# A change to a kernel

A Trainium2 kernel in Tile. Each change is traced through the code before it is run; then its result is given, and at the end why.

## The inputs

From the reference program:

~~~python
D_MODEL = 1024
BATCH = 1
SEQ = 512
DEPTH = 1
ATT_HEADS = 8
ATT_HEAD_DIM = 64
ATT_WIDTH = ATT_HEADS * ATT_HEAD_DIM
ATT_PATTERNS = ((128, 1), (512, 4), (2048, 16))
ATT_BLOCK = 128
SSD_HEADS = 8
SSD_HEAD_DIM = 64
SSD_WIDTH = SSD_HEADS * SSD_HEAD_DIM
SSD_GROUPS = 2
SSD_STATE = 128
SSD_CHUNK = 128
SSD_CONV_CH = SSD_WIDTH + 2 * SSD_GROUPS * SSD_STATE
DT_MIN = 0.001
DT_MAX = 0.1
LRU_WIDTH = 512
LRU_BLOCKS = 8
LRU_BLOCK_W = LRU_WIDTH // LRU_BLOCKS
LRU_C = 8.0
CONV_WIDTH = 4
D_MIX = ATT_WIDTH + SSD_WIDTH + LRU_WIDTH
IN_COLS = 3 * ATT_WIDTH + SSD_WIDTH + SSD_CONV_CH + SSD_HEADS + 2 * LRU_WIDTH
D_FF = ((8 * D_MODEL + 3 * 256 - 1) // (3 * 256)) * 256
NORM_EPS = 1e-6
SSD_NORM_EPS = 1e-5
DEPTH_2 = 2
NSA_HEADS = 8
NSA_HEAD_DIM = 64
NSA_KV_HEADS = 2
NSA_GROUP = NSA_HEADS // NSA_KV_HEADS
NSA_WIDTH = NSA_HEADS * NSA_HEAD_DIM
KV_WIDTH = NSA_KV_HEADS * NSA_HEAD_DIM
CMP_LEN = 32
CMP_STRIDE = 16
CMP_HIDDEN = 256
SLC_LEN = 64
SLC_TOPN = 16
def setup_inputs(seed=0):
    out = dict(first_inputs(seed))
    for name, value in second_inputs(seed + 1).items():
        if name != "x":
            out[name + "_2"] = value
    return out
def setup_inputs(seed=0):
    import zlib
    import numpy as np
    out = dict(_drawn_inputs(seed))
    spreads = {}
    factors = {'lru_ba': 8.0,
     'lru_bx': 8.0,
     'ffn1_pre_g_2': 2.844,
     'ffn1_post_g_2': 4.019,
     'nsa_out_g_2': 3.546,
     'ret_gn_g_2': 6.197,
     'mix_post_g_2': 3.093,
     'xa_pre_g_2': 3.572,
     'xa_post_g_2': 3.376,
     'ffn2_pre_g_2': 5.334,
     'ffn2_post_g_2': 7.38}
    for name, (base, spread) in spreads.items():
        noise = np.random.default_rng([zlib.crc32(name.encode()), seed]).standard_normal(out[name].shape)
        drawn = base * np.exp(spread * noise) if base else spread * noise
        out[name] = __import__('jax').numpy.asarray(drawn.astype(out[name].dtype))
    for name, factor in factors.items():
        out[name] = (out[name] * factor).astype(out[name].dtype)
    return out
~~~

## The kernel

This version passes the check below. Parts that the changes do not touch are left out, as marked.

~~~python
import math
from contextlib import ExitStack
import numpy as np
import concourse.bass as bass
import concourse.tile as tile
from concourse import mybir
from concourse._compat import with_exitstack
class Buf:
    def __init__(self, S, cls, shape, dt, slots=None, tile=None):
        self.S, self.cls, self.shape, self.dt = S, cls, shape, dt
        self.tile, self.slot = tile, None
        self.acc = []
        self.users = 0
        self.idx = None
        self.end = 0.0
        self.bytes = shape[1] * 4
    def __getitem__(self, key):
        return Ref(self, 0, self.shape[0], 0, self.shape[1])[key]
    @property
    def all(self):
        return Ref(self, 0, self.shape[0], 0, self.shape[1])
class Ref:
    def __init__(self, buf, p0, p1, c0, c1, fn=None, dt=None):
        self.buf, self.p0, self.p1, self.c0, self.c1, self.fn, self.dt = buf, p0, p1, c0, c1, fn, dt
    @property
    def rects(self):
        return ((self.p0, self.p1, self.c0, self.c1),)
    def __getitem__(self, key):
        a, b = key
        p0, p1, _ = a.indices(self.p1 - self.p0)
        c0, c1, _ = b.indices(self.c1 - self.c0)
        return Ref(self.buf, self.p0 + p0, self.p0 + p1, self.c0 + c0, self.c0 + c1, self.fn, self.dt)
    def f(self, fn):
        return Ref(self.buf, self.p0, self.p1, self.c0, self.c1, fn, self.dt)
    def as_(self, dt):
        return Ref(self.buf, self.p0, self.p1, self.c0, self.c1, self.fn, dt)
    @property
    def n(self):
        return self.c1 - self.c0
    def ap(self):
        a = self.buf.tile[self.p0:self.p1, self.c0:self.c1]
        if self.dt is not None and self.dt != self.buf.dt:
            a = a.bitcast(self.dt)
        return self.fn(a) if self.fn is not None else a
class MRef(Ref):
    def __init__(self, buf, places, w, c0, c1, fn, dt=None):
        super().__init__(buf, 0, 128, c0, c1, fn, dt)
        self.places, self.w = places, w
    @property
    def rects(self):
        return tuple((0, 128, c, c + self.w) for c in self.places)
    def as_(self, dt):
        return MRef(self.buf, self.places, self.w, self.c0, self.c1, self.fn, dt)
class Op:
    __slots__ = ("eng", "cost", "emit", "deps", "kids", "left", "allocs", "bufs", "idx", "prio", "ready", "end",
                 "tail", "acctab")
PSUM_CLS = ("D", "E", "S", "S5", "O", "C", "Z")
class Sched:
    LAT = {"PE": 197.0, "ACT": 142.0, "DVE": 128.0, "POOL": 60.0, "SP": 2000.0}
    SAME = {"PE": 0.0, "ACT": 143.0, "DVE": 127.0, "POOL": 60.0, "SP": 0.0}
    def __init__(self, nc, classes, banks, reserve):
        self.nc = nc
        self.ops, self.bufs = [], []
        self.classes, self.banks, self.reserve = classes, banks, reserve
        self.base = 0
    def buf(self, cls, shape, dt):
        b = Buf(self, cls, shape, dt)
        return b
    def op(self, eng, cost, emit, reads, writes, prio=None, after=None):
        o = Op()
        o.eng, o.cost, o.emit = eng, cost, emit
        o.idx = len(self.ops)
        o.prio = (o.idx if prio is None else prio) + self.base
        o.deps, o.kids, o.allocs, o.bufs = {}, [], [], []
        for refs, w in ((reads, False), (writes, True)):
            for r in refs:
                b = r.buf
                if b not in o.bufs:
                    o.bufs.append(b)
                for (x0, x1, y0, y1) in r.rects:
                    for (p0, p1, c0, c1, other, ow) in b.acc:
                        if (w or ow) and other is not o and p0 < x1 and x0 < p1 and c0 < y1 and y0 < c1:
                            o.deps[other] = max(o.deps.get(other, 0), 1 if ow and not w else 0)
        for refs, w in ((reads, False), (writes, True)):
            for r in refs:
                b = r.buf
                for (x0, x1, y0, y1) in r.rects:
                    if w:
                        b.acc = [x for x in b.acc if x[4] is o or not (
                            x0 <= x[0] and x[1] <= x1 and y0 <= x[2] and x[3] <= y1)]
                    b.acc.append((x0, x1, y0, y1, o, w))
        for b in o.bufs:
            b.users += 1
            if b.cls is not None and b.idx is None:
                b.idx = o.idx
                self.bufs.append(b)
        if after is not None:
            o.deps.setdefault(after, 0)
        for d in o.deps:
            d.kids.append(o)
        o.left = len(o.deps)
        o.ready = 0.0
        o.end = 0.0
        self.ops.append(o)
        return o
    def run(self):
        import collections
        engines = ("PE", "ACT", "DVE", "POOL", "SP")
        free_t = dict.fromkeys(engines, 0.0)
        dma_t = 0.0
        ready = {e: [] for e in engines}
        for o in self.ops:
            if not o.left:
                ready[o.eng].append(o)
        slots = {c: [[0.0, i, True] for i in range(n)] for c, n in self.classes.items()}
        bank_free = [[0.0, True] for _ in range(8)]
        pend_bank = [collections.deque() for _ in range(8)]
        pend_cls = {c: collections.deque() for c in self.classes}
# ... lines 119 to 124 left out
        order = []
        dirty = dict.fromkeys(engines, True)
        best = dict.fromkeys(engines)
        left = len(self.ops)
        def place(o):
            t, found, taken = 0.0, [], set()
            o.allocs = [b for b in o.bufs if b.slot is None and b.cls is not None]
            for b in o.allocs:
                if b.cls in self.banks:
                    c = None
                    for k in self.banks[b.cls]:
                        if bank_free[k][1] and ("b", k) not in taken and pend_bank[k] and (
                                pend_bank[k][0] is b or all(x in o.allocs for x in list(pend_bank[k])[:list(pend_bank[k]).index(b)])):
                            if c is None or bank_free[k][0] < bank_free[c][0]:
                                c = k
                    if c is None:
# ... lines 141 to 144 left out
                else:
                    q = pend_cls[b.cls]
                    fr = [s for s in slots[b.cls] if s[2] and (b.cls, s[1]) not in taken]
                    if not fr:
                        return None
                    if q[0] is not b and not (len(o.allocs) > 1 and q[0] in o.allocs) and len(fr) <= self.reserve.get(b.cls, 10 ** 9):
                        return None
                    s = min(fr, key=lambda s: (s[0], s[1]))
# ... lines 153 to 156 left out
        while left:
            pick = None
            for e in engines:
                if dirty[e]:
                    dirty[e] = False
                    best[e] = None
                    now = free_t[e]
                    cand = ready[e]
                    if e == "SP" and cand:
                        cand = [min(cand, key=lambda o: o.prio)]
                    bk = None
                    for o in cand:
                        if bk is not None and bk[0] <= now and o.prio > bk[1]:
                            continue
                        p = place(o)
# ... lines 172 to 174 left out
                        key = (st, o.prio)
                        if bk is None or key < bk:
                            bk = key
                            best[e] = (st, o, p[1])
                b = best[e]
                if b is not None and (pick is None or b[0] < pick[0]):
                    pick = b
            if pick is None:
# ... lines 183 to 186 left out
                for c, q in pend_cls.items():
                    if q:
                        msg.append(f"{c}: {sum(s[2] for s in slots[c])} free, head {q[0].idx}")
                msg.append(str([(k, x[1], pend_bank[k][0].idx if pend_bank[k] else None) for k, x in enumerate(bank_free)]))
                live = [b for b in self.bufs if b.slot is not None and b.users and b.cls == "cell"]
                msg.append("live " + str([(b.idx, b.users) for b in live]))
                raise RuntimeError("no operation can go: " + "; ".join(msg))
            st, o, found = pick
            e = o.eng
            ready[e].remove(o)
            for b, k in found:
                b.slot = k
                if b.cls in self.banks:
                    bank_free[k][1] = False
                    for kk in self.banks[b.cls]:
                        pend_bank[kk].remove(b)
                else:
                    for s in slots[b.cls]:
                        if s[1] == k:
                            s[2] = False
                    pend_cls[b.cls].remove(b)
            if e == "SP":
                free_t[e] = st + 60.0
                dma_t = max(dma_t, st) + o.cost
                o.end = dma_t
            else:
                o.end = st + o.cost
                free_t[e] = o.end
            order.append((o, st))
            for b in o.bufs:
                b.users -= 1
                b.end = max(b.end, o.end + self.LAT[e])
                if not b.users and b.cls is not None:
                    if b.cls in self.banks:
                        bank_free[b.slot] = [b.end, True]
                    else:
                        for s in slots[b.cls]:
                            if s[1] == b.slot:
                                s[0], s[2] = b.end, True
                    for x in engines:
                        dirty[x] = True
            if found:
                for x in engines:
                    dirty[x] = True
            dirty[e] = True
            for kid in o.kids:
                raw = kid.deps[o]
                lat = (self.SAME[e] if raw else 0.0) if kid.eng == e else self.LAT[e]
                kid.ready = max(kid.ready, o.end + lat)
                kid.left -= 1
                if not kid.left:
                    ready[kid.eng].append(kid)
                    dirty[kid.eng] = True
            left -= 1
        self.est = max(o.end for o, _ in order)
        return order
F32 = mybir.dt.float32
F32R = mybir.dt.float32r
I32 = mybir.dt.int32
AF = mybir.ActivationFunctionType
OP = mybir.AluOpType
AX = mybir.AxisListType
T = 512
TB = 4
DM = 1024
KD = 8
NF = 22
BIG = 1.0e30
C_ID, C_TRI, C_ONE, C_CMPM, C_KDEC = 0, 128, 256, 384, 512
C_CMPB, C_DEC, C_QDEC = 0, 1024, 1536
V_SCW, V_SCB, V_LCW, V_LCB, V_LBA, V_LBX, V_LAM, V_NSA, V_PE = 0, 32, 40, 56, 60, 64, 68, 72, 80
V_N = 144
class Opd:
    def __init__(self, hi, lo):
        self.h, self.l = hi, lo
    def hi(self, k, a, b):
        r = self.h[k]
        return r[:, a:b]
    def lo(self, k, a, b):
        r = self.l[k]
        return r[:, a:b]
class Prog:
    def __init__(self, nc, S, A, pools):
        self.nc, self.S, self.A = nc, S, A
        self.turn = 0
    @staticmethod
    def ps(r):
        return r.buf.cls in PSUM_CLS
    def cell(self, dt=F32, cols=512):
        return self.S.buf("cell", [128, cols], dt)
    def bank(self, cls):
        return self.S.buf(cls, [128, 512], F32)
    def tiny(self, n=16):
        return self.S.buf("tiny", [128, 32], F32)
    def dma(self, dst, src, lag=None):
        nc = self.nc
        cost = (dst.p1 - dst.p0) * dst.n * 4 / 300.0
        after = self.S.ops[-lag] if lag and lag < len(self.S.ops) else None
        return self.S.op("SP", cost, lambda: nc.sync.dma_start(dst.ap(), src), [], [dst], after=after)
    def store(self, dst, src):
        nc = self.nc
        cost = (src.p1 - src.p0) * src.n * 4 / 300.0
        return self.S.op("SP", cost, lambda: nc.sync.dma_start(dst, src.ap()), [src], [])
    def pe(self, mms, prio=None, claim=None):
        nc = self.nc
        cost, rd, wr = 0.0, [], []
        for m in mms:
            if len(m) == 2:
                cost += max(m[0].n, m[1].n) / 1.2 + 2.5
                ins = (m[1],)
            else:
                n = m[0].n
                if m[1].dt == F32R or (m[1].dt is None and m[1].buf.dt == F32R):
                    cost += max(n / 2.4, m[1].n / 1.2) + 2.5
                else:
                    cost += 2 * (max(n, m[1].n) / 1.2 + 2.5)
                ins = (m[1], m[2])
            for r in ins:
                if r not in rd:
                    rd.append(r)
            if m[0] not in wr:
                wr.append(m[0])
        if claim is not None and any(len(m) > 2 and m[3] for m in mms):
            wr.append(claim)
        ident = self.ident
        def emit():
            cache = {}
            def ap(r):
                if id(r) not in cache:
                    cache[id(r)] = r.ap()
                return cache[id(r)]
            for m in mms:
                if len(m) == 2:
                    k = m[1].p1 - m[1].p0
                    p0 = m[1].p0
                    nc.tensor.transpose(ap(m[0]), ap(m[1]), ident[p0:p0 + k, p0:p0 + k].ap())
                else:
                    nc.tensor.matmul(ap(m[0]), ap(m[1]), ap(m[2]), start=m[3], stop=m[4],
                                     skip_group_check=True)
        return self.S.op("PE", cost, emit, rd, wr, prio)
    def act(self, out, in_, func, scale=1.0, bias=None, accum=None, n=None):
        nc = self.nc
        n = n or out.n
        cost = (51.0 if self.ps(in_) else 93.0) + n / 1.2
        rd, wr = [in_], [out]
        for s in (scale, bias):
            if isinstance(s, Ref):
                cost += 93.0
                rd.append(s)
        if accum is not None:
            cost += 93.0
            wr.append(accum)
        def emit():
            kw = {}
            if bias is not None:
                kw["bias"] = bias.ap() if isinstance(bias, Ref) else bias
            if accum is not None:
                kw["accum_out"] = accum.ap()
            nc.scalar.activation(out.ap(), in_.ap(), func, scale=scale.ap() if isinstance(scale, Ref) else scale, **kw)
        return self.S.op("ACT", cost, emit, rd, wr)
    def copy(self, out, in_, scale=1.0):
        return self.act(out, in_, AF.Copy, scale=scale)
    def _dve(self, cost, emit, rd, wr, eng="DVE"):
        return self.S.op(eng, cost, emit, rd, wr)
    def tt(self, out, a, b, op, n=None):
        nc = self.nc
        n = n or out.n
        return self._dve(68 + n / 0.96, lambda: nc.vector.tensor_tensor(out.ap(), a.ap(), b.ap(), op=op), [a, b], [out])
    def ptt(self, out, a, b, op, n=None):
        nc = self.nc
        n = n or out.n
        return self.S.op("POOL", 150 + 2.1 * n, lambda: nc.gpsimd.tensor_tensor(out.ap(), a.ap(), b.ap(), op=op), [a, b], [out])
    def ts(self, out, a, s1, op0, s2=None, op1=None, n=None):
        nc = self.nc
        n = n or out.n
        fast = not self.ps(a) and not self.ps(out)
        cost = 68 + n / (1.92 if fast else 0.96)
        rd = [a]
        for s in (s1, s2):
            if isinstance(s, Ref):
                rd.append(s)
                cost += 61.0
        def emit():
            v1 = s1.ap() if isinstance(s1, Ref) else s1
            v2 = s2.ap() if isinstance(s2, Ref) else s2
            if op1 is None:
                nc.vector.tensor_scalar(out.ap(), a.ap(), v1, None, op0=op0)
            else:
                nc.vector.tensor_scalar(out.ap(), a.ap(), v1, v2, op0=op0, op1=op1)
        return self._dve(cost, emit, rd, [out])
    def stt(self, out, a, s, b, op0, op1, n=None):
        nc = self.nc
        n = n or out.n
        rd = [a, b] + ([s] if isinstance(s, Ref) else [])
        cost = 68 + n / 0.96 + (61 if isinstance(s, Ref) else 0)
        return self._dve(cost, lambda: nc.vector.scalar_tensor_tensor(
            out.ap(), a.ap(), s.ap() if isinstance(s, Ref) else s, b.ap(), op0=op0, op1=op1), rd, [out])
    def addmin(self, out, a, b, acc):
        nc = self.nc
        return self._dve(76 + out.n / 0.96, lambda: nc.vector.tensor_tensor_reduce(
            out.ap(), a.ap(), b.ap(), 1.0, 3.0e38, op0=OP.add, op1=OP.min, accum_out=acc.ap()), [a, b], [out, acc])
    def red(self, out, a, op, n=None):
        nc = self.nc
        return self._dve(68 + (n or a.n) / 0.96, lambda: nc.vector.tensor_reduce(
            out.ap(), a.ap(), axis=AX.X, op=op), [a], [out])
    def recip(self, out, a):
        nc = self.nc
        return self._dve(68 + 8 * out.n / 0.96, lambda: nc.vector.reciprocal(out.ap(), a.ap()), [a], [out])
    def scan(self, out, a, b):
        nc = self.nc
        return self._dve(68 + out.n / 0.96, lambda: nc.vector.tensor_tensor_scan(
            out.ap(), a.ap(), b.ap(), 0.0, op0=OP.mult, op1=OP.add), [a, b], [out])
    def memset(self, out, v, also=()):
        nc = self.nc
        return self._dve(20 + out.n / 0.96, lambda: nc.vector.memset(out.ap(), v), list(also), [out])
    def vcopy(self, out, a, n=None, also=()):
        nc = self.nc
        n = n or out.n
        fast = not self.ps(a) and not self.ps(out)
        return self._dve(68 + n / (1.92 if fast else 0.96), lambda: nc.vector.tensor_copy(out.ap(), a.ap()), [a, *also], [out])
    def split(self, hi, lo, src, scale=None, n=None):
        hi32 = hi.as_(F32)
        if scale is None:
            self.act(hi, src, AF.Copy, n=n)
            self.tt(lo, src, hi32, OP.subtract, n=n)
        else:
            self.act(hi, src, AF.Copy, scale=scale, n=n)
            self.stt(lo, src, scale, hi32, OP.mult, OP.subtract, n=n)
    def rsqrt(self, out, v):
        nc, e = self.nc, self.half
        n = out.n
        return self.S.op("POOL", 260 + 198 * n, lambda: nc.gpsimd.tensor_tensor(
            out.ap(), v.ap(), e[:, 0:n].ap(), op=OP.pow), [v, e], [out])
    def softplus(self, v, out, r):
        self.ts(r[0], v, 0.0, OP.max)
        self.stt(r[1], r[0], -2.0, v, OP.mult, OP.add)
        self.act(r[1], r[1], AF.Exp)
        self.ts(r[2], r[1], 2.0, OP.add)
# ... lines 425 to 432 left out
        self.tt(out, r[0], r[3], OP.add)
    def wload(self, src, n=1024):
        raw = self.S.buf("raw", [128, 1024], F32)
        self.dma(raw[:, :n], src)
        return raw
    def wblock(self, src, n=1024):
        raw = self.wload(src, n)
        w = self.S.buf("w", [128, 2048], F32R)
        hi, lo = w[:, 0:n], w[:, 1024:1024 + n]
        self.act(hi, raw[:, :n], AF.Copy)
        self.tt(lo, raw[:, :n], hi.as_(F32), OP.subtract)
        return w
    def fgroup(self, out, w, x, a, b, k0=0, first=True, last=True, per=2, prio=None):
        for s in range(0, 8, per):
            mms = []
            for k in range(s, s + per):
                h = w[:, k * 128:(k + 1) * 128]
                l = w[:, 1024 + k * 128:1024 + (k + 1) * 128]
                xh, xl = x.hi(k0 + k, a, b), x.lo(k0 + k, a, b)
                mms += [(out, h, xh, first and k == 0, False), (out, h, xl, False, False),
                        (out, l, xh, False, last and k == 7)]
            self.pe(mms, prio, claim=out.buf.all)
    def tgroup(self, outs, w, x, ks, tbs, first, last, n=512, per=2, off=0):
        for tb in tbs:
            mms = []
            for i, k in enumerate(ks):
                h = w[:, i * n:(i + 1) * n]
                l = w[:, 1024 + i * n:1024 + (i + 1) * n]
                xh, xl = x.hi(k, tb * 128, tb * 128 + 128), x.lo(k, tb * 128, tb * 128 + 128)
                o = outs[tb]
                mms += [(o, xh, h, first and i == 0 and (n != 256 or tb % 2 == 0), False), (o, xh, l, False, False),
                        (o, xl, h, False, last and i == len(ks) - 1)]
            self.pe(mms, claim=o.buf.all)
    def tdense(self, cls, src, x, K, tail=4, ntb=TB, n=512, korder=None):
        korder = korder or list(range(K))
        per = 1024 // n if n in (256, 512) else 2
        if n == 256:
# ... lines 470 to 484 left out
        for tb in range(ntb):
# ... lines 486 to 488 left out
    def gain(self, row, lag=60):
        g = [self.cell(), self.cell()]
        for c in range(2):
            self.dma(g[c].all, bass.AP(tensor=row.tensor, offset=row.offset + c * 512, ap=[[0, 128], [1, 512]]), lag)
        return g
    def sumsq(self, src, acc, scale):
        j = self.cell()
        self.act(j[:, :src.n], src, AF.Square, scale=scale, accum=acc)
    def boundary(self, ys, post, pre, final=None, out=None, stage="Z"):
        gp = self.gain(post[0]) if post is not None else None
# ... lines 499 to 501 left out
        def one(tb):
            base, self.S.base = self.S.base, self.S.base - 10 ** 6
            xs = [x[:, tb * DM + c * 512:tb * DM + c * 512 + 512] for c in range(2)]
            xa = x[:, tb * DM:(tb + 1) * DM]
            if ys is not None:
                y = [ys[c][tb][:, :] for c in range(2)]
                if post is not None:
                    r = self.rownorm(y, 1.0 / (32.0 * post[1]), 1e-6 / post[1] ** 2)
                    for c in range(2):
                        z = self.cell()
                        self.tt(z[:, :], y[c], gp[c].all, OP.mult)
                        self.stt(xs[c], z[:, :], r, xs[c], OP.mult, OP.add)
                else:
                    for c in range(2):
                        self.tt(xs[c], y[c], xs[c], OP.add)
            if final is not None:
                r = self.rownorm(xs, 1.0 / 32, 1e-6)
                for c in range(2):
                    self.stt(xs[c], xs[c], r, gf[c].all, OP.mult, OP.mult)
            if pre is not None:
                self.prenorm(xs, gn, tb, self.X, stage)
            if out is not None:
                self.store(out[tb * 128:(tb + 1) * 128, :], xa)
            self.S.base = base
        return one
    def rownorm(self, parts, scale, eps):
        t = self.tiny()
        for c in range(2):
            self.sumsq(parts[c], t[:, c:c + 1], scale)
        self.ts(t[:, 2:3], t[:, 0:1], t[:, 1:2], OP.add, eps, OP.add)
        self.rsqrt(t[:, 3:4], t[:, 2:3])
        return t[:, 3:4]
    def prenorm(self, xs, gn, tb, X, stage):
        r = self.rownorm(xs, 1.0 / 32, 1e-6)
        for c in range(2):
            z = self.cell()
            self.stt(z[:, :], xs[c], r, gn[c].all, OP.mult, OP.mult)
            b = self.bank(stage)
            self.pe([(b[:, k * 128:(k + 1) * 128], z[:, k * 128:(k + 1) * 128]) for k in range(4)])
            hi, lo = X(c, tb)
            src = b[:, :].f(lambda a: a.rearrange("p (k t) -> p k t", k=4))
            self.split(hi, lo, src, n=512)
    def Xslot(self, c, tb):
        def fn(a):
            return a.rearrange("p (k t) -> p k t", t=512)[:, :, tb * 128:(tb + 1) * 128]
        hi = MRef(self.XH, [(c * 4 + k) * 512 + tb * 128 for k in range(4)], 128, c * 2048, (c + 1) * 2048, fn)
        lo = MRef(self.XL, [(c * 4 + k) * 512 + tb * 128 for k in range(4)], 128, c * 2048, (c + 1) * 2048, fn)
        return hi, lo
    def ffn(self, starts, gate, up, down, X):
        nh = 2
        h_hi = [self.cell(F32R) for _ in range(NF)]
        h_lo = [self.cell(F32R) for _ in range(NF)]
        W = {}
        def wts(f):
            if f not in W:
                W[f] = (self.wblock(gate[f]), self.wblock(up[f]))
            return W[f]
        banks = {}
        def ftile(f, a, b):
            if f not in banks:
                banks[f] = (self.bank("Z"), self.bank("Z"))
            for w, bk in zip(wts(f), banks[f]):
                self.fgroup(bk[:, a:b], w, X, a, b)
            if b < 512:
                return
            g, u = (bk[:, :] for bk in banks[f])
            s = self.cell()
            sr = s[:, :]
            self.act(sr, g, AF.Tanh, scale=0.5)
            self.stt(sr, sr, 1.0, g, OP.add, OP.mult)
            self.stt(sr, sr, 0.5, u, OP.mult, OP.mult)
            self.split(h_hi[f].all, h_lo[f].all, sr)
        starts(0)
        starts(1)
        for f in range(nh):
            ftile(f, 0, 256)
        starts(2)
        starts(3)
        for f in range(nh):
            ftile(f, 256, 512)
        for f in range(nh, NF):
            ftile(f, 0, 512)
        H = Opd([b.all for b in h_hi], [b.all for b in h_lo])
        ys = []
        for c in range(2):
            for banks in self.tdense("Z", down[c], H, NF):
                pass
            ys.append(banks)
        return ys
    def stack_q(self, dst, bank, a, b, scale):
        for par in range(2):
            r, o = slice(par * 64, par * 64 + 64), slice(64 - par * 64, 128 - par * 64)
            self.split(dst[par][r, a:b], dst[par][o, a:b], bank[r, a:b], scale=scale)
    def stack_k(self, kh, kl, src, r0):
        r, o = slice(r0, r0 + 64), slice(64 - r0, 128 - r0)
        self.split(kh[r, :], kl[r, :], src)
        self.copy(kh[o, :], src)
        self.vcopy(kl[o, :], kl[r, :])
    def heads(self, units, cls, q, k, strip, v, out, done, gate=None):
        def score(u, b, p, t):
            w = (b + 1) * 128
            s = self.bank(cls)
            c = p[2].buf[:, 384:512] if b == 0 else self.cell()[:, :w]
            qb, (kh, kl) = q(u)[:, b * 128:w], k(u)
            self.pe([(s[:, :w], qb, kh[:, 0:w], True, False), (s[:, :w], qb, kl[:, 0:w], False, True)])
            self.addmin(c, s[:, :w], strip(u)[:, 512 - w:512], t[:, b:b + 1])
            self.act(c, c, AF.Exp, scale=-1.0, bias=t[:, b:b + 1], accum=t[:, 8 + b:9 + b])
            p[b] = c
            if b % 2 == 0:
                self.recip(t[:, 16 + b:18 + b], t[:, 8 + b:10 + b])
                if gate is not None:
                    self.tt(t[:, 16 + b:18 + b], t[:, 16 + b:18 + b], gate(u, b), OP.mult, n=2)
                for i in (b + 1, b):
                    self.scaled(p[i], t[:, 16 + i:17 + i])
        def product(u, j, p, t):
# ... lines 617 to 621 left out
            else:
# ... lines 623 to 625 left out
                h, l = c[0][:, :w], c[1][:, :w]
            self.split(h, l, x[:, :w])
            o, first = out(u)
            self.pe([(o[:, j * 128:512], v(u, j), y, first and j == 3 and y is h, False) for y in (h, l)],
                    claim=o[:, :])
            if j == 0:
                done(u)
        live, pair = None, []
        for u in list(units) + [None]:
# ... lines 635 to 642 left out
    def scaled(self, p, r):
        self.turn = (self.turn + 1) % 3
        if self.turn:
            self.ts(p, p, r, OP.mult)
        else:
            self.copy(p, p, r)
    def unstack(self, dst, o, r0):
        t = self.cell()
        self.copy(t[0:64, :], o[64:128, :])
        self.tt(dst[r0:r0 + 64, :], o[0:64, :], t[0:64, :], OP.add)
    def skewed(self, units, front, back, skew=2):
        live = []
        for u in units:
            live.append((u, front(u)))
            if len(live) > skew:
                back(*live.pop(0))
            yield
        for u in live:
            back(*u)
            yield
    def strip(self, i):
        c = self.cell()
        self.dma(c.all, self.A["strips"][i], 60)
        return c
    def mix1(self, starts, X):
        A, S = self.A, self.S
        F, v = A["in_f"], self.vec
        cells = {}
        def fnew(i, a, b, bank):
            w = cells.setdefault(("w", i), None) or self.wblock(F[i])
            cells["w", i] = w
            self.fgroup(bank[:, a:b], w, X, a, b)
        def conv(dst, bank, w, bcol, nt, tile):
            wc = [v[:, w + kk * nt + tile:w + kk * nt + tile + 1] for kk in range(4)]
            self.act(dst[:, :], bank[:, :], AF.Identity, scale=wc[3], bias=v[:, bcol + tile:bcol + tile + 1])
            for kk in range(3):
                s = 3 - kk
                self.stt(dst[:, s:512], bank[:, 0:512 - s], wc[kk], dst[:, s:512], OP.mult, OP.add)
        xbc = []
        def evac_x(i, bk):
            c, th = self.cell(), self.cell()
            conv(c, bk, V_SCW, V_SCB, 8, i)
            self.act(th[:, :], c[:, :], AF.Tanh, scale=0.5)
            self.stt(c[:, :], th[:, :], 1.0, c[:, :], OP.add, OP.mult)
            xbc.append(c)
        nh = 4
# ... lines 689 to 698 left out
        bk = self.bank("D")
# ... lines 700 to 708 left out
        def zdense():
            for zb in self.tdense("D", A["in_t"][1], X, KD, tail=0):
                yield
            Z = []
            for tb in range(TB):
                c, th = self.cell(), self.cell()
                self.act(th[:, :], zb[tb][:, :], AF.Tanh, scale=0.5)
                self.stt(c[:, :], th[:, :], 1.0, zb[tb][:, :], OP.add, OP.mult)
                Z.append(c)
            ssd["z"] = Z
            yield
        def vdense():
            for vb in self.tdense("D", A["in_t"][0], X, KD, tail=0):
                yield
            for tb in range(TB):
                cs = [self.cell(F32R), self.cell(F32R)]
                for i in range(2):
                    src = vb[tb][:, i * 256:(i + 1) * 256].f(lambda a: a.rearrange("p (h d) -> p h d", d=64))
                    self.split(cs[i][:, :].f(s64(0)), cs[i][:, :].f(s64(1)), src, n=256)
                V.append(cs)
            yield
# ... lines 730 to 748 left out
        def attention():
            ob, st, sums = {}, {}, {}
            def strip(h):
                if h not in st:
                    st[h] = self.strip(h)
                return st[h]
            def keys(h):
                while not V:
                    next(r)
                while len(k) <= h:
                    next(qk)
                return k[h]
            def queries(h):
                keys(h)
                return q[h]
            def out(h):
                first = h not in ob
                if first:
                    ob[h] = self.bank("O")
                return ob[h], first
            def done(h):
                if h % 2 == 0:
                    sums[h // 2] = self.cell()
                self.unstack(sums[h // 2], ob[h], (h % 2) * 64)
                if h % 2:
                    self.split(att_hi[h // 2].all, att_lo[h // 2].all, sums[h // 2][:, :])
# ... lines 775 to 779 left out
        def lru():
# ... lines 781 to 789 left out
            for pair in range(2):
# ... lines 791 to 824 left out
                rd = [t[:, :] for t in taus]
                def roots(rd=rd):
                    for t in rd:
                        nc.scalar.activation(t.ap(), t.ap(), AF.Sqrt, scale=1.0, bias=self.guard.ap())
# ... lines 829 to 838 left out
        def ssd_mix():
# ... lines 840 to 845 left out
            R = lambda i: d[:, i * 32:(i + 1) * 32]
# ... lines 847 to 867 left out
            for c in range(4):
# ... lines 869 to 880 left out
                for g in range(2):
# ... lines 882 to 886 left out
                    L = self.cell()
# ... lines 888 to 940 left out
        self.dma(ssdn.all, bass.AP(tensor=row.tensor, offset=row.offset, ap=[[0, 128], [1, 512]]))
        zd = zdense()
        def rest():
            yield from zd
            yield from lru()
            yield from vdense()
# ... lines 947 to 951 left out
        O = Opd(ks, kl)
        ys = []
        for c, cls in ((0, "D"), (1, "C")):
# ... lines 955 to 959 left out
    def mix2(self, l, starts, X):
        A, S = self.A, self.S
        F, v = A["in2_f"][l], self.vec
        W = {}
        def wt(i):
            if i not in W:
                W[i] = self.wblock(F[i])
            return W[i]
        def ftile(i, a, b, cls="D"):
            bk = self.bank(cls)
            self.fgroup(bk[:, a:b], wt(i), X, a, b)
            return bk
        q = []
        def evac_q(i, bk, a, b):
            if 2 * i >= len(q):
                q.extend([self.cell(F32R), self.cell(F32R)])
            self.stack_q(q[2 * i:2 * i + 2], bk, a, b, -0.125)
# ... lines 977 to 988 left out
        w2 = self.cell()
# ... lines 990 to 1069 left out
        raw = [self.cell() for _ in range(4)]
        PTC = [(self.cell(F32R), self.cell(F32R)) for _ in range(2)]
        def few():
# ... lines 1073 to 1080 left out
            for b in range(TB):
# ... lines 1082 to 1085 left out
                P = p[:, 0:256]
# ... lines 1087 to 1104 left out
        def nsa():
            ob, st = {}, {}
            def strip(u):
                if u[0] not in st:
                    st[u[0]] = self.strip(8 + u[0])
                return st[u[0]]
            def out(u):
                h = u[0]
                first = h not in ob
                if first:
                    ob[h] = self.bank("O")
                return ob[h], first
            def done(u):
                h, br = u
                if br == 0:
                    return
                o, hp, g = ob[h], (h % 4) * 32, h // 4
                self.pe([(o[:, :], cmp["v"][hp:hp + 32, g * 128:(g + 1) * 128], x[hp:hp + 32, :], False, x is PTC[g][1])
                         for x in PTC[g]])
                self.unstack(raw[h // 2], o, (h % 2) * 64)
            def gate(u, b):
                c = b * 24 + u[0] * 3 + 1 + u[1]
                return gt[:, 0:96].f(lambda a: a[:, c:c + 25:24])
            def value(u, j):
                h, br = u
                return VV[j][:, (br * 2 + h // 4) * 128:(br * 2 + h // 4 + 1) * 128]
# ... lines 1131 to 1133 left out
        def rdense():
# ... lines 1135 to 1137 left out
            G, V = [self.cell() for _ in range(TB)], [self.cell() for _ in range(TB)]
# ... lines 1139 to 1247 left out
        def early():
            yield from kvd
            yield from rdense()
# ... lines 1251 to 1255 left out
        O = Opd(Xh, Xl)
        ys = []
        for c, cls in ((0, "D"), (1, "C")):
# ... lines 1259 to 1263 left out
    def mem_kv(self, l, kv):
        A = self.A
# ... lines 1266 to 1269 left out
        for tb in range(2):
# ... lines 1271 to 1286 left out
        M = Opd([mh[k // 2][:, (k % 2) * 256:(k % 2) * 256 + 256] for k in range(8)],
                [ml[k // 2][:, (k % 2) * 256:(k % 2) * 256 + 256] for k in range(8)])
        K, V = [[self.cell(F32R) for _ in range(4)] for _ in range(2)], [[None] * 2 for _ in range(2)]
# ... lines 1290 to 1303 left out
    def xattn(self, l, starts, X):
        A = self.A
        K, V = self.kv["k"], self.kv["v"]
        Q = [(self.cell(F32R), self.cell(F32R)) for _ in range(8)]
        W = {}
        hb = [self.bank("D") for _ in range(4)]
        def qtile(i, a, b):
            if i not in W:
                W[i] = self.wblock(A["xa_wq"][l, i])
            bk = hb[i] if i < 4 else self.bank("D")
            self.fgroup(bk[:, a:b], W[i], X, a, b)
            if b < 512:
                return
            a = 0
            self.split(Q[i][0][:, a:b], Q[i][1][:, a:b], bk[:, a:b], scale=-0.0625)
# ... lines 1319 to 1328 left out
        def dense():
            for i in range(4, 8):
                qtile(i, 0, 512)
                yield
# ... lines 1333 to 1377 left out
        for _ in attn([2, 3]):
            pass
        O = Opd([b.all for b in Oh], [b.all for b in Ol])
        ys = []
        for c, cls in ((0, "D"), (1, "C")):
# ... lines 1383 to 1387 left out
    first = gens[0][0]
# ... lines 1389 to 1401 left out
STOP = 10
@with_exitstack
def kernel_body(ctx: ExitStack, tc: tile.TileContext, A, out):
# ... lines 1405 to 1407 left out
    banks = {"Z": list(range(8)), "D": [0, 1, 2, 3], "S": [4, 5, 6], "E": [0, 1], "S5": [2, 3, 4, 5, 6], "O": [7], "C": [4, 5, 6, 7]}
    reserve = {"cell": 4, "tiny": 4}
    pool = ctx.enter_context(tc.tile_pool(name="sb", bufs=1))
    psum = ctx.enter_context(tc.tile_pool(name="ps", bufs=1, space=bass.MemoryType.PSUM))
    ctx.enter_context(tc.manual_schedule())
    S = Sched(nc, classes, banks, reserve)
    P = Prog(nc, S, A, None)
    def static(name, cols, dt=F32):
        return Buf(S, None, [128, cols], dt, tile=pool.tile([128, cols], dt, name=name, tag=name))
    P.x = static("x", TB * DM)
    P.XH, P.XL = static("xh", KD * T, F32R), static("xl", KD * T, F32R)
    P.cst, P.vec = static("cst", 516), static("vec", V_N)
    P.ident = P.cst[:, C_ID:C_ID + 128]
    P.ones = P.cst[:, C_ONE:C_ONE + 128]
    lamb, rows, gd = static("lam", 64), static("rows", 24), static("few", 9)
    P.lam, P.ssdrow, P.guard, P.half = lamb.all, rows.all, gd[:, 0:1], gd[:, 1:9]
    X = Opd([P.XH[:, k * T:(k + 1) * T] for k in range(KD)], [P.XL[:, k * T:(k + 1) * T] for k in range(KD)])
    P.X = P.Xslot
    P.memset(P.half, -0.5)
    for tb in range(TB):
# ... lines 1428 to 1456 left out
        last = i == len(steps) - 1
        st = P.boundary(ys, post, None if last else pre, final=final, out=out if last else None)
    for tb in range(TB):
        st(tb)
    for o, _ in S.run():
        for b in o.allocs:
            if b.cls in banks:
                b.tile = psum.tile([128, 512], F32, name=f"bank{b.slot}", tag=f"bank{b.slot}")
            else:
                b.tile = pool.tile([128, shapes[b.cls]], b.dt, name=f"{b.cls}{b.slot}", tag=f"{b.cls}{b.slot}")
# ... lines 1467 to 1482 left out
    bias = slopes[None, None, :, None] * (t[:, :, None, :] - (16 * n + 15.5)[:, :, None, :])
# ... lines 1484 to 1494 left out
    def fb(w):
        k, n = w.shape[-2:]
        w = w.reshape(w.shape[:-2] + (k // 128, 128, n // 128, 128))
        w = np.moveaxis(w, -2, -4)
        return np.ascontiguousarray(np.swapaxes(w, -3, -2)).reshape(w.shape[:-3] + (128, k))
    def tb(w, m=512, t=2):
        k, n = w.shape[-2:]
        w = w.reshape(w.shape[:-2] + (k // (128 * t), t, 128, n // m, m))
        w = np.moveaxis(w, -2, -5)
        return np.ascontiguousarray(np.swapaxes(w, -3, -2)).reshape(w.shape[:-3] + (128, t * m))
    def cols(v):
        return v.reshape(-1, 128).T
# ... lines 1507 to 1544 left out
def kernel(**inputs):
    import concourse.bacc as _bacc
    from concourse.bass_utils import run_bass_kernel_spmd as _run
    arrays = _arrays({n: np.asarray(v) for n, v in inputs.items()})
    nc = _bacc.Bacc("TRN2", target_bir_lowering=False, num_devices=1)
    A = {n: nc.dram_tensor(f"in_{n}_dram", v.shape, mybir.dt.from_np(v.dtype), kind="ExternalInput").ap()
         for n, v in arrays.items()}
    out = nc.dram_tensor("out_0_dram", (T, DM), F32, kind="ExternalOutput").ap()
    with tile.TileContext(nc) as tc:
        kernel_body(tc, A, out)
    r = _run(nc, [{f"in_{n}_dram": v for n, v in arrays.items()}], core_ids=[0])
    return r.results[0]["out_0_dram"].reshape(1, T, DM)
~~~

## The check

Each version is built for the chip and then run in the instruction-level simulator with its race detector on. The run must end, and the outputs must be finite and agree with the reference within bounds. A version can fail by a data race, a semaphore race, a deadlock, NaN or inf, wrong values, a read of memory that it has not written, or a refusal by the build. The simulator fills memory that was never written with NaN and refuses most reads of bytes that still belong to an earlier tile. Tile gives a tile its slot at its first write; tiles of one tag take their slots in the order in which the code first writes them, while other ready work may be reordered; a deadlock over slots is found when the kernel is built.

## Change 1, to the kernel above

~~~diff
--- before.py
+++ after.py
@@ -256,6 +256,7 @@
 C_CMPB, C_DEC, C_QDEC = 0, 1024, 1536
 V_SCW, V_SCB, V_LCW, V_LCB, V_LBA, V_LBX, V_LAM, V_NSA, V_PE = 0, 32, 40, 56, 60, 64, 68, 72, 80
 V_N = 144
+PLAN = "TPPSSPSSPSSPPPP"
 class Opd:
     def __init__(self, hi, lo):
         self.h, self.l = hi, lo
@@ -269,6 +270,7 @@
     def __init__(self, nc, S, A, pools):
         self.nc, self.S, self.A = nc, S, A
         self.turn = 0
+        self.keep = None
     @staticmethod
     def ps(r):
         return r.buf.cls in PSUM_CLS
@@ -541,12 +543,72 @@
             hi, lo = X(c, tb)
             src = b[:, :].f(lambda a: a.rearrange("p (k t) -> p k t", k=4))
             self.split(hi, lo, src, n=512)
+            if self.keep is not None:
+                base, self.S.base = self.S.base, 0
+                j = (tb % 2) * 128
+                for kk in range(2):
+                    d = self.keep.setdefault((c, kk, tb // 2), None) or self.cell()
+                    self.keep[c, kk, tb // 2] = d
+                    f2 = lambda a, j=j: a.rearrange("p (k t) -> p k t", k=2)[:, :, j:j + 128]
+                    self.act(MRef(d, [j, 256 + j], 128, 0, 512, f2),
+                             b[:, kk * 256:(kk + 1) * 256].f(lambda a: a.rearrange("p (k t) -> p k t", k=2)),
+                             AF.Copy, n=256)
+                self.S.base = base
     def Xslot(self, c, tb):
         def fn(a):
             return a.rearrange("p (k t) -> p k t", t=512)[:, :, tb * 128:(tb + 1) * 128]
         hi = MRef(self.XH, [(c * 4 + k) * 512 + tb * 128 for k in range(4)], 128, c * 2048, (c + 1) * 2048, fn)
         lo = MRef(self.XL, [(c * 4 + k) * 512 + tb * 128 for k in range(4)], 128, c * 2048, (c + 1) * 2048, fn)
         return hi, lo
+    def terms(self, keep):
+        b = lambda c, h: [keep[c, kk, h] for kk in range(2)]
+        out = []
+        for a, b_ in ((b(0, 1), b(0, 0)), (b(1, 1), None), (b(1, 1), b(0, 1)), (b(1, 0), None)):
+            if b_ is None:
+                b_ = out[0] if len(out) == 1 else out[1]
+            t = [self.cell() for _ in range(2)]
+            for kk in range(2):
+                self.tt(t[kk].all, a[kk].all, b_[kk].all, OP.subtract)
+            out.append(t)
+        res = []
+        for t in out:
+            parts = [(self.cell(F32R), self.cell(F32R)) for _ in range(2)]
+            for kk in range(2):
+                self.split(parts[kk][0].all, parts[kk][1].all, t[kk].all)
+            res.append(parts)
+        return res
+    def sweights(self, src, f, cells):
+        if cells:
+            raw = []
+            for i in range(2):
+                for h in range(2):
+                    c = self.cell()
+                    self.dma(c.all, src[f + i][:, h * 512:(h + 1) * 512], 60)
+                    raw.append(c.all)
+        else:
+            rs = [self.wload(src[f + i]) for i in range(2)]
+            raw = [r[:, h * 512:(h + 1) * 512] for r in rs for h in range(2)]
+        a11, a12, a21, a22 = raw
+        s1, s2, s3, s4 = [self.cell() for _ in range(4)]
+        self.tt(s1.all, a21, a22, OP.add)
+        self.tt(s2.all, s1.all, a11, OP.subtract)
+        self.tt(s3.all, a11, a21, OP.subtract)
+        self.tt(s4.all, a12, s2.all, OP.subtract)
+        return [(a11, s2.all), (s3.all, s1.all), (a12, s4.all)], a22
+    def wpair(self, parts):
+        w = self.S.buf("w", [128, 2048], F32R)
+        for i, r in enumerate(parts):
+            self.split(w[:, i * 512:(i + 1) * 512], w[:, 1024 + i * 512:1024 + (i + 1) * 512], r)
+        return w
+    def hgroup(self, out, w, i, x, first=False):
+        for s in range(0, 4, 2):
+            mms = []
+            for k in range(s, s + 2):
+                h = w[:, i * 512 + k * 128:i * 512 + (k + 1) * 128]
+                l = w[:, 1024 + i * 512 + k * 128:1024 + i * 512 + (k + 1) * 128]
+                xh, xl = x(k)
+                mms += [(out, h, xh, first and k == 0, False), (out, h, xl, False, False), (out, l, xh, False, False)]
+            self.pe(mms, claim=out.buf.all)
     def ffn(self, starts, gate, up, down, X):
         nh = 2
         h_hi = [self.cell(F32R) for _ in range(NF)]
@@ -557,6 +619,14 @@
                 W[f] = (self.wblock(gate[f]), self.wblock(up[f]))
             return W[f]
         banks = {}
+        def glu(f, g, u):
+            s = h_lo[f].all.as_(F32)
+            th = self.cell()
+            self.act(th.all, g, AF.Tanh, scale=0.5)
+            self.stt(th.all, th.all, 1.0, g, OP.add, OP.mult)
+            self.stt(s, th.all, 0.5, u, OP.mult, OP.mult)
+        def parts(f):
+            self.split(h_hi[f].all, h_lo[f].all, h_lo[f].all.as_(F32))
         def ftile(f, a, b):
             if f not in banks:
                 banks[f] = (self.bank("Z"), self.bank("Z"))
@@ -564,23 +634,59 @@
                 self.fgroup(bk[:, a:b], w, X, a, b)
             if b < 512:
                 return
-            g, u = (bk[:, :] for bk in banks[f])
-            s = self.cell()
-            sr = s[:, :]
-            self.act(sr, g, AF.Tanh, scale=0.5)
-            self.stt(sr, sr, 1.0, g, OP.add, OP.mult)
-            self.stt(sr, sr, 0.5, u, OP.mult, OP.mult)
-            self.split(h_hi[f].all, h_lo[f].all, sr)
+            glu(f, *(bk[:, :] for bk in banks[f]))
+            parts(f)
+        def fpair(f):
+            ws = [self.sweights(src, f, cells) for src, cells in ((gate, False), (up, True))]
+            bk = [(self.bank("Z"), self.bank("Z")) for _ in ws]
+            X_ = lambda k0, a: lambda k: (X.hi(k0 + k, a, a + 256), X.lo(k0 + k, a, a + 256))
+            T_ = lambda t: lambda k: tuple(y[:, (k % 2) * 256:(k % 2) * 256 + 256] for y in T[t][k // 2])
+            for (w, _), (b0, b1) in zip(ws, bk):
+                p, q, r, s = b0[:, 0:256], b0[:, 256:512], b1[:, 0:256], b1[:, 256:512]
+                w0 = self.wpair(w[0])
+                self.hgroup(p, w0, 0, X_(0, 0), True)
+                self.hgroup(q, w0, 1, T_(1))
+                self.tt(q, q, p, OP.add)
+                w1 = self.wpair(w[1])
+                self.hgroup(r, w1, 0, T_(2), True)
+                self.tt(r, r, q, OP.add)
+                self.hgroup(s, w1, 1, T_(0))
+                self.tt(q, q, s, OP.add)
+                self.tt(s, s, r, OP.add)
+            for (w, _), (b0, b1) in zip(ws, bk):
+                w2 = self.wpair(w[2])
+                self.hgroup(b0[:, 0:256], w2, 0, X_(4, 0))
+                self.hgroup(b0[:, 256:512], w2, 1, X_(4, 256))
+            w3 = self.wpair([w for _, w in ws])
+            glu(f, bk[0][0][:, :], bk[1][0][:, :])
+            for i in range(2):
+                self.hgroup(bk[i][1][:, 0:256], w3, i, T_(3))
+            glu(f + 1, bk[0][1][:, :], bk[1][1][:, :])
+        self.keep = {}
         starts(0)
         starts(1)
         for f in range(nh):
             ftile(f, 0, 256)
         starts(2)
         starts(3)
+        keep, self.keep = self.keep, None
         for f in range(nh):
             ftile(f, 256, 512)
-        for f in range(nh, NF):
-            ftile(f, 0, 512)
+        f, late = nh, []
+        for c in PLAN:
+            if c == "T":
+                T = self.terms(keep)
+            elif c == "P":
+                ftile(f, 0, 512)
+                f += 1
+            else:
+                fpair(f)
+                late += [f, f + 1]
+                f += 2
+            if len(late) == 2 * PLAN.count("S"):
+                for i in late:
+                    parts(i)
+                late = [None] * 100
         H = Opd([b.all for b in h_hi], [b.all for b in h_lo])
         ys = []
         for c in range(2):
~~~

### Trace

1. The diff, hunk by hunk.
   - `PLAN = "TPPSSPSSPSSPPPP"`: a module constant.
   - `self.keep = None`: a new field on `Prog`.
   - `prenorm`: while `keep` is set, two ACT copies per `(c, tb)` go from the transpose bank `b` into cells `keep[c, kk, tb // 2]`.
   - `terms`: 8 difference cells, then 16 F32R cells of split parts.
   - `sweights`: four weight blocks `a11..a22`, from two `raw` buffers or four cells, plus cells `s1..s4`.
   - `wpair`: one `w` buffer, two 512-column blocks, high and low.
   - `hgroup`: two PE ops of six matmuls each.
   - `ffn`: `glu`, `parts`, and `fpair` with four "Z" banks and DVE adds between half banks; a loop over `PLAN`.

2. Does `PLAN` cover `NF = 22` tiles? `f` starts at 2. PP takes it to 4, SS to 8, P to 9, SS to 13, P to 14, SS to 18, PPPP to 22. There are six S, so `late` reaches 12 after the sixth, `parts` runs for all 12, and `late` becomes 100 entries, which never equals 12 again. Each of the 22 tiles gets `h_hi` and `h_lo` once. This closes.

3. Are the kept cells fully written? For `c=0, tb=0`: `j=0`, and `b[:, 0:256]` holds k = 0, 1 for 128 tokens; the destination rects are columns 0:128 and 256:384 of `keep[0,0,0]`. For `tb=1`, `j=128` fills 128:256 and 384:512. `tb=2,3` fill the cells with index 1. After `starts(3)` all 8 cells are whole, and `keep, self.keep = self.keep, None` comes after that. `MRef.rects` names the two places, so the scheduler's dependencies match the bytes. ACT reading PSUM and writing SBUF is legal. `j=j` binds the offset early, although `emit` runs late. This closes.

4. Does `T = self.terms(keep)` break another use of `T`? It becomes local to `ffn`, and `fpair` reads it by closure after the leading "T". No other printed line of `ffn` uses the global 512. The name is sound.

5. Is the seven-product algebra right? Blocks are b11 = `b(0,0)`, b12 = `b(0,1)`, b21 = `b(1,0)`, b22 = `b(1,1)`. `terms` gives T1 = b12-b11, T2 = b22-T1 (`len(out)==1`), T3 = b22-b12, T4 = b21-T2 (`out[1]`).
   `sweights` gives s1 = a21+a22, s2 = s1-a11, s3 = a11-a21, s4 = a12-s2. In `fpair`, p = a11·b11 and q = s2·T2, then q+p; r = s3·T3, then r+q; s = s1·T1; then q+s and s+r. Later p gains a12·b21, q gains s4·b22, and r gains a22·T4. These are the four output blocks, with `[p|q]` for f and `[r|s]` for f+1. On paper it is right, provided each add adds both operands.

6. Are the weight and term indices right? `T_(t)(3)` takes `T[t][1]`, columns 256:512, the block of k = 3. `hgroup` at `i=1, k=3` reads high columns 896:1024 and low columns 1920:2048, both written by `wpair`. Nothing is unwritten here.

7. Do the accumulation bits hold? `hgroup(p, ..., True)` starts on bank `b0`, with `claim=out.buf.all` ordering q's matmuls after it. The start clears the bits of the whole bank on each quadrant it writes. q's first matmul has no start, meets clear bits and overwrites; its later ones add. The Trainium skill's PSUM page says VectorE writes leave the bits alone, so after `tt(q, q, p)` the bits stay set and `w2`'s matmuls add onto the DVE result. r and s share `b1` the same way. The bits are consistent.

8. Can PE write s while DVE works on r in the same bank? `Sched` compares rectangles, so 0:256 and 256:512 have no edge in its model. Tile itself serializes a same-bank pair of two engines within a tensor, and it makes the semaphores. The collision closes.

9. Are the operands of the new DVE adds legal? `p, q, r, s` are slices of `self.bank("Z")`, and `kernel_body` places "Z" with `psum.tile`. So `self.tt(q, q, p, OP.add)` emits `nc.vector.tensor_tensor` with output q, first input q and second input p, all in PSUM.
   The same holds for `self.tt(r, r, q, ...)`, `self.tt(q, q, s, ...)` and `self.tt(s, s, r, ...)`: four instructions per weight, eight per `fpair`, six pairs per `ffn`. The skill's PSUM page allows a VectorE instruction at most one tensor input from PSUM; given two, trn2 reads the second as zeros and reports no error.
   Does any line stage one input in SBUF first? None: `tt` passes `a.ap()` and `b.ap()` directly. The older printed forms with a PSUM operand pair it with SBUF: `unstack` copies `o[64:128, :]` to a cell, and `conv` adds a bank to `dst`. This place stays open as a fault on every schedule.

10. What would that rule do if the build let it through? q would stay P6 rather than P1+P6, r would stay P7, and s would stay P5. Three of the four output blocks would lose products, a large finite error. The operand is thus outside the hardware rules either way; a builder's operand check would stop it before any value exists.

11. Are the other new operands legal? `glu` has one bank input per DVE instruction (`th` and `g`, then `th` and `u`). `terms`, `sweights` and `wpair` work wholly in SBUF. `parts` reads `h_lo` as F32, ACT writes `h_hi`, then DVE overwrites `h_lo` in place at equal addresses. These close.

12. Could slots run out? At the sixth S, live cells include 18 `h_lo`, 6 `h_hi`, 16 term parts and the 12 of the pair's two `sweights`. The class counts are in lines left out, so no verdict is drawn.

13. Weighing. Algebra, bits, indices and first writes close. What remains certain is the set of two-PSUM-input `tensor_tensor` adds, present in every `fpair` regardless of schedule. The forecast is a refusal of that operand form at the build; if the build does not look, wrong values are the next likely result. Slot exhaustion is only possible.

Verdict before the run: the build refuses it (chance of passing: 17 in 100).

### Result

The version was refused by the build.

~~~text
AssertionError: tensor_tensor: in0 and in1 cannot both be in PSUM; an instruction reads at most one non-scalar input from PSUM (copy one to SBUF first)
  line 1660, in kernel: kernel_body(tc, A, out)
  line 1573, in kernel_body: o.emit()
  line 356, in <lambda>: return self._dve(68 + n / 0.96, lambda: nc.vector.tensor_tensor(out.ap(), a.ap(), b.ap(), op=op), [a, b], [out])
~~~

## Trying a fix

Step 9 found this fault: `in0` and `in1` in the message are `q` and `p` of the first add in `fpair`, emitted by `tt` at line 356. All four adds are mended, staged in the spent `s2` cell.

~~~diff
--- before.py
+++ after.py
@@ -647,11 +647,14 @@
                 self.hgroup(p, w0, 0, X_(0, 0), True)
                 self.hgroup(q, w0, 1, T_(1))
-                self.tt(q, q, p, OP.add)
+                m, n = w[0][1][:, 0:256], w[0][1][:, 256:512]
+                self.copy(m, p)
+                self.tt(m, q, m, OP.add)
                 w1 = self.wpair(w[1])
                 self.hgroup(r, w1, 0, T_(2), True)
-                self.tt(r, r, q, OP.add)
+                self.tt(r, r, m, OP.add)
                 self.hgroup(s, w1, 1, T_(0))
-                self.tt(q, q, s, OP.add)
-                self.tt(s, s, r, OP.add)
+                self.tt(q, s, m, OP.add)
+                self.copy(n, r)
+                self.tt(s, s, n, OP.add)
             for (w, _), (b0, b1) in zip(ws, bk):
                 w2 = self.wpair(w[2])
~~~

Each add now reads one bank and one SBUF half, and the four sums are unchanged. The cell of `s2` was last read by `wpair(w[0])` and by the `s4` subtraction, both recorded earlier, so no new cell is asked for; it only lives longer. The emission order had already been found when the message came, which suggests that slots suffice, though with little proven margin. A later operand fault or value error could still show. Chance of passing: 83 in 100.

The patched version was refused by the build.

~~~text
DOES NOT COMPILE: [INTERNAL_ERROR] [NCC_INLA001] Unhandled exception with message: === BIR verification failed ===
Reason: Instruction output is consumed by FP32r matmult I-5562 but is not rounded to FP32r
Instruction: I-3355
Opcode: TensorScalarPtr
Instruction Source: (TensorScalarPtr: I-3355)Source Kernel "kernel:"File "kernel.py",line 384
Output index: 0
Argument AP:
Access Pattern: [[512,128],[1,512]]
Offset: 0
Memory Location: {cell36_3354}@SB<0,192128>(128x2048)#Internal DebugInfo: <cell36_3354||[128, 512]>
[cut]
~~~

### A second try, on top of the first

The first try mended its fault: the operand assertion is gone, and a second fault that it hid now shows. The message is cut, but it blames I-3355, a `TensorScalarPtr` from line 384, the lambda of `stt`, writing all 512 columns of `cell36_3354`; matmul I-5562 consumes that output, which is not rounded to FP32r. The change brought this in with `s = h_lo[f].all.as_(F32)` in `glu`: the third DVE step writes plain F32 into an F32R tile that the down product reads. `parts` later overwrites it with the rounded low part, yet the verifier still objects to the first writer. Rounding `s` itself would lose its low bits. The unsplit value therefore needs an F32 cell. `th` can hold it in place, as before the change, until `parts` splits it; this covers both `ftile` and `fpair`.

~~~diff
--- before.py
+++ after.py
@@ -621,11 +621,11 @@
         banks = {}
         def glu(f, g, u):
-            s = h_lo[f].all.as_(F32)
-            th = self.cell()
+            th = vals[f] = self.cell()
             self.act(th.all, g, AF.Tanh, scale=0.5)
             self.stt(th.all, th.all, 1.0, g, OP.add, OP.mult)
-            self.stt(s, th.all, 0.5, u, OP.mult, OP.mult)
+            self.stt(th.all, th.all, 0.5, u, OP.mult, OP.mult)
+        vals = {}
         def parts(f):
-            self.split(h_hi[f].all, h_lo[f].all, h_lo[f].all.as_(F32))
+            self.split(h_hi[f].all, h_lo[f].all, vals[f].all)
         def ftile(f, a, b):
             if f not in banks:
~~~

`h_hi` and `h_lo` are now written only as F32R by `split`, and no other new line writes F32 into such a tile. A late tile still holds one cell, and `glu` needs one instead of two; `parts` needs two new cells before it frees one. At the sixth S that is about 37 cells for 18 tiles, below the 44 that all 22 need, so slots likely suffice. A shifted schedule or an unseen value error remains possible. Chance of passing: 80 in 100.

The patched version passed the check.

The run confirms that two changes together pass the check: staging in the spent `s2` cell, and keeping unsplit values in `th`. No run tested either fully alone, and the patched version was not run on a chip. In the second cause, "the third DVE step" should read the second: `glu` has one ACT step, then two `stt` steps. The slot estimate of the second try could not be checked against the class counts, which are in lines left out. The staging cures the operand fault. For the second fault, the rounded write of `parts` already came before the down product's read, so by the code the values are the same; the move to an F32 cell satisfies the verifier and does not mend a value. The patch keeps all seven products. It gives up the early freeing of `s2`.

## Why change 1 failed

Two rules decide the case. The build allows a `tensor_tensor` at most one input from PSUM, and the PSUM page of the Trainium skill states the same limit for a VectorE instruction. `tt` itself does not guard it: it passes both operands straight on. In the passing kernel its printed callers kept to the limit because each passes at most one bank operand: `unstack` pairs one with an SBUF cell, and `wblock` has both inputs in SBUF.

The second rule comes from the verifier: the output of an `stt` that an FP32r matmul consumes must be rounded to FP32r, and it applied this to an earlier writer of the tile as well. Before the change `ftile` formed the value in a separate F32 cell, and `split` alone wrote `h_hi` and `h_lo`, both as F32R.

On a chip. The build refuses this version, so no program exists and nothing reaches a chip.

The trace in hindsight. Step 9 decided the first refusal, by asking for each new add where both inputs live and whether anything stages one in SBUF. Its count holds: four adds per weight, eight per `fpair`, six pairs. Step 10 turned this into a build refusal, relying on an unprinted builder check that the message confirms.

Step 11 closed too much. It noticed that `parts` reads `h_lo` as F32 and overwrites it in place, and checked only the addresses. It did not ask in which type `glu` writes a tile that a matmul later reads as F32R, and that write brought the second refusal.

Step 12's tally is too high for any one moment: `h_lo` 16 and 17 are first written in `glu`, and by then the adds and `w2`'s matmuls have used all but one of the pair's 12 `sweights` cells and, in this last pair, 12 of the 16 term parts. Since the class counts are in lines left out, it rightly drew no verdict. The first refusal already showed that `S.run()` finished, so its "no operation can go" error was not raised; the patched version then ran to the end, so the slots suffice there.

The patched version keeps the algebra of step 5 and the matmul adds of step 7 onto DVE results in q and r, and r and s still share one bank as in step 8. Its pass bears these steps out.

To carry over. When a change adds a VectorE elementwise instruction with two tensor inputs, such as `tensor_tensor`, check where each of them lives: at most one may be in PSUM, so if both are there, the instruction cannot stand as it is; bringing one to SBUF first cures it, as here. When it reuses an F32R tile as scratch, check the type of every write to it: here the build refused a plain F32 write to bytes that an FP32r matmul reads, although a rounded write comes in between.
